# Two-layer hybrid transformer: attention, gated linear attention, convolution, dense and expert feed-forward

A Trainium2 kernel in raw Bass, and a series of changes to it. Each change is traced through the code, then its result is given.

The kernel runs two layers over 512 tokens held as eight 128-channel tiles in `xT`: a norm, an input projection, gated linear attention, softmax attention, a convolution, an output projection and a feed-forward part. Layer 0 has a dense feed-forward in two blocks, and layer 1 sums eight gated experts into `yacc`. Most weights are loaded by the sync engine into `raw`, split into a high part by the scalar engine and a low part by the vector engine, and multiplied by the tensor engine into banks of `ps`, which has eight. Every engine has its own instruction stream, and semaphores such as `split_used`, `lo_ready`, `st_ready` and `down_out` order producers and consumers. In `ffn`, the down products alternate between banks 4 and 5, and the vector add that finishes draining one raises `down_out[l]`.

## The inputs

The reference program's inputs, by name, type and shape:

~~~text
x: float32 [1, 256, 1024]
c: float32 [1, 1024]
ctx: float32 [1, 256, 1024]
c_ctx: float32 [1024]
w_mod: float32 [2, 1024, 6144]
b_mod: float32 [2, 6144]
norm1_g: float32 [2, 1024]
norm2_g: float32 [2, 1024]
w_in: float32 [2, 1024, 2848]
w_out: float32 [2, 1024, 1024]
attn_sink: float32 [2, 8]
gla_w2_f: float32 [2, 16, 256]
gla_b_f: float32 [2, 256]
gla_w2_b: float32 [2, 16, 256]
gla_b_b: float32 [2, 256]
gla_norm_g: float32 [2, 64]
conv_w: float32 [2, 3, 256]
ffn_w_gu: float32 [1, 1024, 5632]
ffn_w_down: float32 [1, 2816, 1024]
router_w: float32 [1, 1024, 8]
expert_w_gu: float32 [1, 8, 1024, 2816]
expert_w_down: float32 [1, 8, 1408, 1024]
final_norm_g: float32 [1024]
~~~

## The kernel

This version passes the check below. Parts that the changes do not touch are left out, as marked.

~~~python
from contextlib import ExitStack
import numpy as np
import concourse.bass as bass
from concourse import mybir
F32 = mybir.dt.float32
F32R = mybir.dt.float32r
I32 = mybir.dt.int32
U32 = mybir.dt.uint32
ALU = mybir.AluOpType
ACT = mybir.ActivationFunctionType
AX = mybir.AxisListType
P = 128
D = 1024
KT = D // P
CTX, LAT = 256, 256
T = CTX + LAT
NTT = T // P
EPS = 1e-6
LAYERS = 2
HEADS, HD = 8, 64
AT = HEADS * HD // P
CH = 64
NCH = T // CH
GT = 2
TAU = 16.0
FM = 16
FJ = 11
NE = 8
MODT = 6 * D // P
UNIT = KT * P
DUNIT = FJ * P
R = 5
H = 3
PROJ, OUT, BLOCK = FM + 8, KT, 2 * FJ + KT
M0 = 16
LA, LK, LQ, AK, AQ, SB, SC, SX = 0, 1, 3, 5, 6, 10, 12, 14
def build(nc, d, out):
    ctx = ExitStack()
    with ctx:
        def sb(name, shape, dt=F32, stack=ctx):
            return stack.enter_context(nc.sbuf_tensor(name, shape, dt))
# ... lines 42 to 52 left out
        reset = sb("reset", [P, T])
        iota = sb("iota", [P, NE])
        c_raw = sb("c_raw", [P, 2 * KT])
        c_act = sb("c_act", [P, 2 * KT])
        b_mod = sb("b_mod", [P, LAYERS, 2 * MODT])
        norm_g = sb("norm_g", [P, LAYERS, 2, 2 * KT])
        final_g = sb("final_g", [P, KT])
        sink = sb("sink", [P, LAYERS, HEADS])
        w2 = sb("w2", [CH, LAYERS, GT * P])
        gla_b = sb("gla_b", [P, LAYERS, 2, GT])
        gla_g = sb("gla_g", [P, LAYERS])
        conv_w = sb("conv_w", [P, LAYERS, 3, 2])
        router = sb("router", [P, KT, NE])
        mod = sb("mod", [P, LAYERS, 2 * MODT])
        gain = sb("gain", [P, LAYERS, 2, 2 * KT])
# ... lines 68 to 71 left out
        hf = sb("hf", [P, 2, T])
        negsink = sb("negsink", [P, LAYERS, HEADS])
        mx = sb("mx", [P, NTT * HEADS])
        negm = sb("negm", [P, NTT * HEADS])
        psumrow = sb("psumrow", [P, NTT * HEADS])
        esink = sb("esink", [P, HEADS])
        rden = sb("rden", [P, HEADS])
        decay = sb("decay", [P, 2, GT * NCH])
        gss = sb("gss", [P, NTT * 8])
        logits = sb("logits", [P, 2, NE])
        top = sb("top", [P, 2, 8])
        topi = sb("topi", [P, 2, 8], U32)
        topf = sb("topf", [P, 2, 8])
        gate2 = sb("gate2", [P, 2, 4])
        pick = sb("pick", [P, 2, 2, NE])
        region = ExitStack()
        hhi = sb("hhi", [P, KT, T], F32R, region)
# ... lines 89 to 96 left out
        gqb = sb("gqb", [P, GT, T])
        gkt = sb("gkt", [P, NTT, GT * P])
        region = ExitStack()
        fhi = sb("fhi", [P, FJ, T], F32R, region)
        flo = sb("flo", [P, FJ, T], F32R, region)
        sg = sb("sg", [P, 2, T], F32, region)
        yacc = sb("yacc", [P, KT, LAT], F32, region)
        cb = sb("cb", [P, NE, LAT], F32, region)
        diag = sb("diag", [P, 2, 2, P], F32, region)
        region.close()
# ... lines 107 to 114 left out
        cx = sb("cx", [P, 2, 2, LAT + 2], F32, region)
        vt = sb("vt", [P, NTT, 384], F32, region)
        gate = sb("gate", [P, NTT, 512], F32, region)
        part = ExitStack()
        state = sb("state", [P, 2, NCH + 1, GT * CH], F32, part)
        am = sb("am", [P, 2, 4 * P], F32, part)
        go = sb("go", [P, NTT, 512], F32, part)
        part.close()
        asc = sb("asc", [P, 3072], F32, region)
# ... lines 124 to 132 left out
        ps = ctx.enter_context(nc.psum_tensor("ps", [P, 8, 512], F32))
        def sem(name):
            return ctx.enter_context(nc.semaphore(name))
# ... lines 136 to 169 left out
        kt_done = sems("kt_done", LAYERS)
        kt_out = sems("kt_out", LAYERS)
        dec_ready = sems("dec_ready", LAYERS)
        u_done = sems("u_done", LAYERS)
        st_ready = sems("st_ready", LAYERS)
        at_done = sems("at_done", LAYERS)
        am_ready = sems("am_ready", LAYERS)
# ... lines 177 to 186 left out
        s_done = sems("s_done", LAYERS)
        negm_ready = sems("negm_ready", LAYERS)
        p_ready = sems("p_ready", LAYERS)
        pT_done = sems("pT_done", LAYERS)
# ... lines 191 to 206 left out
        down_done = sems("down_done", LAYERS)
        down_out = sems("down_out", LAYERS)
        swiglu_ready = sem("swiglu_ready")
        lg_done = sem("lg_done")
# ... lines 211 to 228 left out
        MODS_AFTER = [1] * 16 + [2] * 8
# ... lines 230 to 246 left out
        V_MOE = V_OUT1 + OUT
        GAP = n_before_ffn0 - V_FFN0
# ... lines 249 to 267 left out
        def _(sp):
# ... lines 269 to 278 left out
            def ffn(l, v0, blocks):
                with sp.Fori(0, blocks) as i:
                    for r in range(BLOCK):
                        src, n = block_unit(l, i, r)
                        sp.wait_ge(lo_ready, i * BLOCK + (v0 + r - R + 1))
                        slot = (v0 + GAP + r) % R
                        sp.dma_start(raw[:, slot, 0:n], src).then_inc(landed[slot], 16)
            ffn(0, V_FFN0, 2)
            for n, (src, cols, _s) in enumerate(after):
# ... lines 288 to 290 left out
                sp.dma_start(raw[:, slot, 0:cols], src).then_inc(landed[slot], 16)
            ffn(1, V_MOE, NE)
            for n in range(H):
                v = V_MOE + NE * BLOCK + n
                sp.wait_ge(lo_ready, v - R + 1)
                slot = (v + GAP) % R
                sp.dma_start(raw[:, slot, 0:UNIT], d["w_gu"][1][NE * 2 * FJ + n]).then_inc(landed[slot], 16)
            for k in range(KT):
                sp.wait_ge(out_ready, k + 1)
# ... lines 300 to 305 left out
            if i is None:
                act.wait_ge(landed[slot], 16 * (u // R + 1))
            else:
                act.wait_ge(landed[slot], i * (16 * per_iter // R) + 16 * (u // R + 1))
            if base >= H:
                act.wait_ge(split_used, vi - H + 1)
            nc.scalar.activation(whi[:, base % H, 0:cols], raw[:, slot, 0:cols], ACT.Copy).then_inc(hi_ready, 1)
        def split_lo(dve, base, per_iter, i, cols):
            vi = base if i is None else i * per_iter + base
            slot = u_of(base) % R
            dve.wait_ge(hi_ready, vi + 1)
            nc.vector.tensor_tensor(wlo[:, base % H, 0:cols], raw[:, slot, 0:cols],
                                    whi[:, base % H, 0:cols].bitcast(F32), ALU.subtract).then_inc(lo_ready, 1)
        def x_ready(eng, n, k):
            if n == 0:
                if k == 0:
                    eng.wait_ge(x_in, 16)
            elif n in (1, 3):
                eng.wait_ge(x_mixed[n // 2], k + 1)
            elif n == 2:
                eng.wait_ge(down_out[0], 1 + KT + k + 1)
            else:
                eng.wait_ge(x_last, k + 1)
        def first_col(n):
            return CTX if n >= 3 else 0
        def q_col(l):
            return CTX if l else 0
        def att_tiles(l):
            return [2, 3] if l else [2, 3, 0, 1]
        def gla_tiles(dr):
            return [0, 1, 2, 3] if dr == 0 else [1, 0, 3, 2]
        def gla_chunks(dr):
            return [0, 1] if dr == 0 else [1, 0]
        def gla_reads(l):
            return range(2 if l else 0, NTT)
        @block.tensor
        def _(pe):
            mods = [0]
            def mod_unit():
                n = mods[0]
                mods[0] += 1
# ... lines 347 to 371 left out
            def projection(l):
# ... lines 373 to 381 left out
                def tm(v, i, n, t0):
                    pe.wait_ge(lo_ready, v + 1)
                    s = v % H
                    for kk in range(2):
                        k = 2 * i + kk
                        for t in range(t0, NTT):
                            o = ps[:, 2 + t, 0:n]
                            wh, wl = whi[:, s, kk * n:(kk + 1) * n], wlo[:, s, kk * n:(kk + 1) * n]
# ... lines 390 to 396 left out
                for n, kind in enumerate(kinds):
# ... lines 398 to 402 left out
                    else:
                        if n == 14:
                            pe.wait_ge(v_out[l], NTT)
                        tm(v + n, n - 14, 512, 2 if l else 0)
                    if l == 0:
                        for _ in range(MODS_AFTER[n]):
                            mod_unit()
            def gla(l):
                reads = list(gla_reads(l))
                n_u = n_at = n_o = 0
                for dr in range(2):
                    if dr == 0:
                        pe.wait_ge(fm_out[l], 14)
                        pe.wait_ge(cx_out[l], 2)
                        pe.wait_ge(v_out[l], NTT)
                        pe.wait_ge(g_out[l], len(reads))
                    else:
                        pe.wait_ge(o_out[l], len(reads))
                    for p in range(GT):
                        nc.tensor.matmul(ps[:, 2 * dr + p, :], w2[32 * dr:32 * dr + 32, l, p * P:(p + 1) * P],
                                         la[32 * dr:32 * dr + 32, :], start=True, stop=True
                                         ).then_inc(z_done[l], 1)
                    pe.wait_ge(e_used[l], 4 * dr + 4)
                    if dr:
                        pe.wait_ge(st_ready[l], 2 * NTT)
                    for p in range(GT):
                        for t in range(NTT):
                            mm = nc.tensor.transpose(ps[:, 4 + p, t * P:(t + 1) * P], gk[:, p, t * P:(t + 1) * P],
                                                     ident[:, :])
                        mm.then_inc(kt_done[l], 1)
                    pe.wait_ge(kt_out[l], GT * (dr + 1))
                    if dr == 0 and l == 0:
                        pe.wait_ge(mod_out, 2)
                    for step, t in enumerate(gla_tiles(dr)):
                        if n_u >= 2:
                            pe.wait_ge(st_ready[l], 2 * (n_u - 1))
                        for c in range(2):
                            for p in range(GT):
                                for hh in range(2):
                                    rows = slice(CH * c, CH * c + CH)
                                    mm = nc.tensor.matmul(
                                        ps[CH * hh:CH * hh + CH, (6, 4)[n_u % 2] + c, p * CH:(p + 1) * CH],
                                        gkt[rows, t, p * P + CH * hh:p * P + CH * hh + CH],
                                        vt[rows, t, P + (2 * p + hh) * CH:P + (2 * p + hh + 1) * CH],
                                        start=True, stop=True)
# ... lines 448 to 460 left out
                        pe.wait_ge(am_ready[l], n_at)
                        pe.wait_ge(st_ready[l], 8 * dr + 2 * step + 1)
                        if n_o:
                            pe.wait_ge(o_out[l], n_o)
                        for h in range(4):
                            a = 2 * (h % 2) + h // 2
                            nc.tensor.matmul(ps[:, 2 + h % 2, h // 2 * CH:(h // 2 + 1) * CH],
                                             am[:, dr, a * P:(a + 1) * P],
                                             vt[:, t, P + h * CH:P + (h + 1) * CH], start=(h < 2), stop=False,
                                             skip_group_check=True)
                        for ci, c in enumerate(gla_chunks(dr)):
                            for h in range(4):
                                p, b = h // 2, CH * (h % 2)
                                mm = nc.tensor.matmul(
                                    ps[CH * c:CH * c + CH, 2 + h % 2, p * CH:(p + 1) * CH],
                                    gqb[b:b + CH, p, t * P + CH * c:t * P + CH * c + CH],
                                    state[b:b + CH, dr, 2 * step + ci, p * CH:(p + 1) * CH],
                                    start=False, stop=(ci == 1), skip_group_check=True)
                        mm.then_inc(o_done[l], 1)
                        n_o += 1
                pe.wait_ge(y_ready[l], 1)
                pe.wait_ge(st_ready[l], 4 * NTT)
                for f in range(GT):
                    for n, t in enumerate(reads):
                        mm = nc.tensor.transpose(ps[:, 4 + f, t * P:(t + 1) * P],
                                                 gb[:, n // 2, (n % 2) * 256 + f * P:(n % 2) * 256 + (f + 1) * P],
                                                 ident[:, :])
                    mm.then_inc(yT_done[l], 1)
            def attention(l):
                tiles = att_tiles(l)
                for j in range(AT + 1):
                    src = aq[:, j, CTX:T] if j < AT else ak[:, CTX:T]
                    mm = nc.tensor.matmul(ps[:, j // 2, (j % 2) * LAT:(j % 2) * LAT + LAT], rot[:, :], src,
                                          start=True, stop=True)
                mm.then_inc(rot_done[l], 1)
                n_items = len(tiles) * HEADS
                pe.wait_ge(rope_out[l], 1)
                pe.wait_ge(mixlo[l], GT)
                def keys(i):
                    return 4 if tiles[i // HEADS] >= 2 else 2
                def scores(i):
                    t, h = tiles[i // HEADS], i % HEADS
                    b = CH * (h % 2)
                    if i >= 3:
# ... lines 505 to 515 left out
                def pv(i):
                    h = i % HEADS
                    pe.wait_ge(pT_out[l], i + 1)
                    if h == 0 and i:
                        pe.wait_ge(osb_ready[l], i // HEADS)
                    kv = CH * (h % 2)
                    for k in range(keys(i)):
# ... lines 523 to 548 left out
            def out_projection(l):
                v0 = V_OUT1 if l else V_OUT0
                c0 = q_col(l)
                n_att = len(att_tiles(l))
                pe.wait_ge(mixlo[l], 4)
                pe.wait_ge(alo_ready[l], n_att)
                for m in range(KT):
                    v = v0 + m
                    pe.wait_ge(lo_ready, v + 1)
                    if m >= 2:
                        pe.wait_ge(x_mixed[l], m - 1)
                    fm_tile(v, ps[:, m % 2, c0:T], lambda k: hhi[:, k, c0:T], lambda k: hlo[:, k, c0:T],
                            KT).then_inc(split_used, 1)
                    if m:
                        norm_sum(2 * l + 1, m - 1)
                norm_sum(2 * l + 1, KT - 1)
            def ffn(l, v0, blocks):
                c0 = q_col(l)
                pe.wait_ge(hlo_done, KT * (2 * l + 1) + KT)
                with pe.Fori(0, blocks) as i:
                    for j in range(FJ):
                        for part in range(2):
                            r = 2 * j + part
                            v = v0 + r
                            pe.wait_ge(lo_ready, i * BLOCK + (v + 1))
                            if part == 0 and j >= 2:
                                pe.wait_ge(fh_ready[l], i * FJ + (j - 1))
                            fm_tile(v, ps[:, 2 * part + j % 2, c0:T], lambda k: hhi[:, k, c0:T],
                                    lambda k: hlo[:, k, c0:T], KT).then_inc(split_used, 1)
                    pe.wait_ge(flo_ready[l], i * FJ + FJ)
                    for m in range(KT):
                        v = v0 + 2 * FJ + m
                        pe.wait_ge(lo_ready, i * BLOCK + (v + 1))
                        if m == 0:
                            pe.wait_ge(down_out[l], i * KT + 1)
                        if m >= 2:
                            pe.wait_ge(down_out[l], i * KT + m)
                        fm_tile(v, ps[:, 4 + m % 2, c0:T], lambda k: fhi[:, k, c0:T], lambda k: flo[:, k, c0:T],
                                FJ).then_inc(split_used, 1)
            pe.wait_ge(init_done, 1)
            pe.wait_ge(const_in, 16 * N_CONST)
            for k in range(KT):
                norm_sum(0, k)
            for _ in range(M0):
                mod_unit()
            projection(0)
            gla(0)
            attention(0)
            out_projection(0)
            ffn(0, V_FFN0, 2)
            for k in range(KT):
                norm_sum(2, k)
            projection(1)
            gla(1)
            attention(1)
            out_projection(1)
            pe.wait_ge(hlo_done, KT * 3 + KT)
            for t in range(2):
                for k in range(KT):
                    for part in (hhi, hlo):
                        mm = nc.tensor.matmul(ps[:, 7, t * NE:(t + 1) * NE],
                                              part[:, k, CTX + t * P:CTX + (t + 1) * P].bitcast(F32),
                                              router[:, k, :], start=(k == 0 and part is hhi),
                                              stop=(k == KT - 1 and part is hlo))
            mm.then_inc(lg_done, 1)
            for e in range(NE):
                pe.wait_ge(diag_ready, 2 * e + 2)
                if e >= 2:
                    pe.wait_ge(cb_out, e - 1)
                nc.tensor.matmul(ps[:, 4 + e % 2, 0:LAT], ones[:, :], diag[:, e % 2, :, :], start=True,
                                 stop=True).then_inc(cb_done, 1)
            ffn(1, V_MOE, NE)
            for k in range(KT):
                norm_sum(4, k)
        @block.scalar
        def _(act):
# ... lines 625 to 684 left out
            def gla(l):
                reads = list(gla_reads(l))
                n_o = 0
                for dr in range(2):
# ... lines 689 to 714 left out
                    for p in range(GT):
                        act.wait_ge(kt_done[l], 2 * dr + p + 1)
                        if dr and p == 0:
                            act.wait_ge(u_done[l], NTT)
                        nc.scalar.activation(gkt[:, :, p * P:(p + 1) * P],
                                             ps[:, 4 + p, :].rearrange("p (t n) -> p t n", t=NTT),
                                             ACT.Copy).then_inc(kt_out[l], 1)
                    for t in gla_tiles(dr):
                        if t in reads:
# ... lines 724 to 742 left out
            def attention(l):
                tiles = att_tiles(l)
                n_items = len(tiles) * HEADS
                def keys(i):
                    return 4 if tiles[i // HEADS] >= 2 else 2
                def tail(n):
                    act.wait_ge(sk_ready[l], n + 1)
# ... lines 750 to 755 left out
                for i in range(n_items + 3):
                    if i >= 11 and i % 8 == 3:
                        tail((i - 11) // 8)
                    if i < n_items:
                        act.wait_ge(negm_ready[l], i + 1)
                        if i >= 3:
                            act.wait_ge(pT_done[l], i - 2)
# ... lines 763 to 773 left out
            def out_projection(l):
                v0 = V_OUT1 if l else V_OUT0
                if l == 0:
                    for n in range(H):
                        hi(v0 + n)
                for m in range(KT):
                    if m:
                        norm_squares(2 * l + 1, m - 1)
                    if m + H < KT:
                        hi(v0 + m + H)
                    else:
                        split_hi(act, None, v0 + m + H, None, None, UNIT)
                norm_squares(2 * l + 1, KT - 1)
                norm_scale(2 * l + 1)
                norm_hi(2 * l + 1)
            def ffn(l, v0, blocks):
                c0 = q_col(l)
                with act.Fori(0, blocks) as i:
                    for r in range(BLOCK):
                        j = r // 2
                        if r < 2 * FJ and r % 2 == 0:
                            act.wait_ge(split_used, i * BLOCK + (v0 + r + 1))
                            if j >= 2:
                                act.wait_ge(fh_ready[l], i * FJ + (j - 1))
                            nc.scalar.activation(sg[:, j % 2, c0:T], ps[:, j % 2, c0:T], ACT.Silu
                                                 ).then_inc(sg_ready[l], 1)
                        if r < 2 * FJ and r % 2 == 1:
                            act.wait_ge(fh_ready[l], i * FJ + (j + 1))
                            nc.scalar.activation(fhi[:, j, c0:T], hf[:, j % 2, c0:T], ACT.Copy
                                                 ).then_inc(fhi_ready[l], 1)
                        b = v0 + r + H
                        cols = DUNIT if 2 * FJ <= r + H < BLOCK else UNIT
                        split_hi(act, None, b, BLOCK, i, cols)
# ... lines 807 to 831 left out
            nc.scalar.activation(gate2[:, :, 1:2], gate2[:, :, 0:1], ACT.Exp).then_inc(tope_ready, 1)
            for e in range(NE):
                act.wait_ge(cb_done, e + 1)
                nc.scalar.activation(cb[:, e, :], ps[:, 4 + e % 2, 0:LAT], ACT.Copy).then_inc(cb_out, 1)
            ffn(1, V_MOE, NE)
            for k in range(KT):
                norm_squares(4, k)
            norm_scale(4)
        @block.gpsimd
        def _(pool):
# ... lines 842 to 847 left out
            def ffn(l, blocks):
                c0 = q_col(l)
                with pool.Fori(0, blocks) as i:
                    for j in range(FJ):
                        pool.wait_ge(fhi_ready[l], i * FJ + (j + 1))
                        nc.gpsimd.tensor_tensor(flo[:, j, c0:T], hf[:, j % 2, c0:T], fhi[:, j, c0:T].bitcast(F32),
                                                ALU.subtract).then_inc(flo_ready[l], 1)
# ... lines 855 to 858 left out
            norm_lo(3)
            ffn(1, NE)
        @block.vector
        def _(dve):
            V = nc.vector
# ... lines 864 to 881 left out
            def norm_apply(n):
                c0 = first_col(n)
                l, which = n // 2, n % 2
                dve.wait_ge(rs_ready, n + 1)
                for k in range(KT):
                    then(V.tensor_tensor(xn[:, k % 2, c0:T], xT[:, k, c0:T], rs[:, c0:T], ALU.mult))
                    if k >= 2:
                        dve.wait_ge(hlo_done, KT * n + k - 1)
                    for kind, a, b in kinds_of(c0):
                        sh = 2 * (3 * KT * which + k) + kind
                        ins = V.tensor_scalar(hf[:, k % 2, a:b], xn[:, k % 2, a:b],
                                              gain[:, l, which, 2 * k + kind:2 * k + kind + 1],
                                              mod[:, l, sh:sh + 1], ALU.mult, ALU.add)
                        if kind == 1:
                            ins.then_inc(hf_ready, 1)
            def projection(l):
                v0 = V_PROJ1 if l else 0
                c0 = q_col(l)
                kinds = ["f"] * 5 + ["v"] * 4 + ["f"] * 5 + ["g"] * 4 + ["f"] * 6
                f = 0
                for n, kind in enumerate(kinds):
                    if n == 8:
                        dve.wait_ge(split_used, v0 + n + 1)
                        for t in range(NTT):
                            V.tensor_copy(vt[:, t, :], ps[:, 2 + t, 0:384]).then_inc(v_out[l], 1)
                    if kind == "f":
                        if f >= SX:
                            g = f - SX
                            dve.wait_ge(split_used, v0 + n + 1)
                            dve.wait_ge(fm_out[l], SC + g + 1)
                            if g == 0:
                                then(V.memset(cx[:, :, :, :], 0.0))
                            s0 = c0 // CTX
                            V.tensor_tensor(cx[:, g, s0:2, 1:LAT + 1],
                                            ps[:, f % 2, c0:T].rearrange("p (s n) -> p s n", n=LAT),
                                            s_c[:, g, c0:T].rearrange("p (s n) -> p s n", n=LAT),
                                            ALU.mult).then_inc(cx_out[l], 1)
                        f += 1
                    if n + H < PROJ or l:
                        lo(v0 + n + H)
            def conv(l):
                c0 = q_col(l)
                s0 = c0 // CTX
                dve.wait_ge(cx_out[l], 2)
                for g in range(2):
                    y = s_c[:, g, c0:T].rearrange("p (s n) -> p s n", n=LAT)
                    then(V.tensor_scalar(y, cx[:, g, s0:2, 1:LAT + 1], conv_w[:, l, 1, g:g + 1], None, ALU.mult))
                    then(V.scalar_tensor_tensor(y, cx[:, g, s0:2, 0:LAT], conv_w[:, l, 0, g:g + 1], y,
                                                ALU.mult, ALU.add))
                    then(V.scalar_tensor_tensor(y, cx[:, g, s0:2, 2:LAT + 2], conv_w[:, l, 2, g:g + 1], y,
                                                ALU.mult, ALU.add))
                    ins = V.tensor_tensor(s_b[:, g, c0:T], s_c[:, g, c0:T], s_b[:, g, c0:T], ALU.mult)
                    if g == 0:
                        then(ins)
                ins.then_inc(conv_out[l], 1)
            def gla(l):
# ... lines 938 to 944 left out
                for dr in range(2):
# ... lines 946 to 981 left out
                    for step, t in enumerate(gla_tiles(dr)):
                        n_u = NTT * dr + step
                        if t in reads:
                            dve.wait_ge(at_done[l], n_at + 1)
# ... lines 986 to 992 left out
                        for ci, c in enumerate(gla_chunks(dr)):
                            for p in range(GT):
                                col = p * NCH + 2 * t + c
                                ins = V.scalar_tensor_tensor(
# ... lines 997 to 999 left out
                                    ps[:, (6, 4)[n_u % 2] + c, p * CH:(p + 1) * CH], ALU.mult, ALU.add)
                            ins.then_inc(st_ready[l], 1)
                            dve.wait_ge(st_ready[l], 2 * n_u + ci + 1)
                n = len(reads)
                t0 = reads[0]
                o4 = go[:, t0:NTT, :]
                sqv = gtt[:, :, :, :].rearrange("p a g t -> p (a g t)")[:, 0:512 * n]
                dve.wait_ge(o_out[l], 2 * n)
                then(V.tensor_tensor(sqv.rearrange("p (t n) -> p t n", t=n), o4, o4, ALU.mult))
                V.tensor_reduce(gss[:, 0:8 * n], sqv.rearrange("p (h n) -> p h n", n=CH), AX.X, ALU.add
                                ).then_inc(ss_ready[l], 1)
                then(V.tensor_tensor(o4, o4, gate[:, t0:NTT, :], ALU.mult))
                dve.wait_ge(grs_ready[l], 1)
                oh = o4.rearrange("p t (h n) -> p (t h) n", n=CH)
# ... lines 1014 to 1026 left out
            def attention(l):
                tiles = att_tiles(l)
                n_items = len(tiles) * HEADS
                dve.wait_ge(y_ready[l], 1)
                dve.wait_ge(yT_done[l], GT)
                dve.wait_ge(rot_done[l], 1)
                r1 = rt1.rearrange("p (j n) -> p j n", j=AT)
                r2 = rt2.rearrange("p (j n) -> p j n", j=AT)
                V.tensor_tensor(r1, aq[:, :, CTX:T], cos[:, :].rearrange("p (o n) -> p o n", o=1
                                                                        ).broadcast_to([P, AT, LAT]), ALU.mult)
                then(V.tensor_tensor(r2, ps[:, 0:2, :].rearrange("p b (j n) -> p (b j) n", j=2),
                                     sin[:, :].rearrange("p (o n) -> p o n", o=1).broadcast_to([P, AT, LAT]),
                                     ALU.mult))
                then(V.tensor_tensor(aq[:, :, CTX:T], r1, r2, ALU.add))
                then(V.tensor_tensor(rt1[:, 0:LAT], ak[:, CTX:T], cos[:, :], ALU.mult))
                then(V.tensor_tensor(rt2[:, 0:LAT], ps[:, 2, 0:LAT], sin[:, :], ALU.mult))
                V.tensor_tensor(ak[:, CTX:T], rt1[:, 0:LAT], rt2[:, 0:LAT], ALU.add).then_inc(rope_out[l], 1)
                def tail(n):
                    cols = slice(n * HEADS, (n + 1) * HEADS)
                    if n:
                        dve.wait_ge(esk_ready[l], n)
                    dve.wait_ge(negm_ready[l], (n + 1) * HEADS)
                    V.tensor_tensor(esink[:, :], sink[:, l, :], negm[:, cols], ALU.add).then_inc(sk_ready[l], 1)
                    dve.wait_ge(esk_ready[l], n + 1)
                    dve.wait_ge(p_ready[l], (n + 1) * HEADS)
                    then(V.tensor_tensor(rden[:, :], psumrow[:, cols], esink[:, :], ALU.add))
                    then(V.reciprocal(rden[:, :], rden[:, :]))
                    dve.wait_ge(pv_done[l], (n + 1) * HEADS)
                    if n:
                        dve.wait_ge(oT_done[l], n)
                    V.tensor_tensor(osb.rearrange("p (h n) -> p h n", n=HD),
                                    ps[:, 5, :].rearrange("p (h n) -> p h n", n=HD),
                                    rden[:, :].rearrange("p (h o) -> p h o", o=1).broadcast_to([P, HEADS, HD]),
                                    ALU.mult).then_inc(osb_ready[l], 1)
                    dve.wait_ge(ahi_ready[l], n + 1)
                    t = tiles[n]
                    V.tensor_tensor(hlo[:, 0:AT, t * P:(t + 1) * P],
                                    ps[:, 6, :].rearrange("p (j n) -> p j n", j=AT),
                                    hhi[:, 0:AT, t * P:(t + 1) * P].bitcast(F32), ALU.subtract
                                    ).then_inc(alo_ready[l], 1)
                for i in range(n_items):
                    if i >= 11 and i % 8 == 3:
                        tail((i - 11) // 8)
                    t, h = tiles[i // HEADS], i % HEADS
                    n_k = 4 if t >= 2 else 2
                    dve.wait_ge(s_done[l], i + 1)
# ... lines 1073 to 1076 left out
                    V.tensor_scalar(negm[:, i:i + 1], mx[:, i:i + 1], -(HD ** -0.5), negsink[:, l, h:h + 1],
                                    ALU.mult, ALU.min).then_inc(negm_ready[l], 1)
                tail(len(tiles) - 1)
            def out_projection(l):
                v0 = V_OUT1 if l else V_OUT0
                c0 = q_col(l)
                if l == 0:
                    take_mods(1, 0, MODT, 3)
                    make_gain(1, 0)
                    make_gain(1, 1)
                    for n in range(H):
                        lo(v0 + n)
                for m in range(KT):
                    dve.wait_ge(split_used, v0 + m + 1)
                    for kind, a, b in kinds_of(c0):
                        g = 2 * (2 * KT + m) + kind
                        ins = V.scalar_tensor_tensor(xT[:, m, a:b], ps[:, m % 2, a:b], mod[:, l, g:g + 1],
                                                     xT[:, m, a:b], ALU.mult, ALU.add)
                        if kind == 1:
                            ins.then_inc(x_mixed[l], 1)
                    lo(v0 + m + H, UNIT)
                norm_apply(2 * l + 1)
            def ffn(l, v0, blocks):
                c0 = q_col(l)
                dve.sem_inc(down_out[l], 1)
                with dve.Fori(0, blocks) as i:
                    for r in range(BLOCK):
                        if r < 2 * FJ and r % 2 == 1:
                            j = r // 2
                            dve.wait_ge(split_used, i * BLOCK + (v0 + r + 1))
                            dve.wait_ge(sg_ready[l], i * FJ + (j + 1))
                            if l == 0:
                                dve.wait_ge(flo_ready[l], i * FJ + (j - 1)) if j >= 2 else None
                                V.tensor_tensor(hf[:, j % 2, c0:T], ps[:, 2 + j % 2, c0:T], sg[:, j % 2, c0:T],
                                                ALU.mult).then_inc(fh_ready[l], 1)
                            else:
                                V.tensor_tensor(sg[:, j % 2, c0:T], ps[:, 2 + j % 2, c0:T], sg[:, j % 2, c0:T],
                                                ALU.mult).then_inc(swiglu_ready, 1)
                                dve.wait_ge(swiglu_ready, i * FJ + (j + 1))
                                dve.wait_ge(flo_ready[l], i * FJ + (j - 1)) if j >= 2 else None
                                V.tensor_tensor(hf[:, j % 2, c0:T], sg[:, j % 2, c0:T],
                                                cb[:, bass.ds(i, 1), :].rearrange("p a n -> p (a n)"),
                                                ALU.mult).then_inc(fh_ready[l], 1)
                        if r >= 2 * FJ:
                            m = r - 2 * FJ
                            dve.wait_ge(split_used, i * BLOCK + (v0 + r + 1))
                            if l == 0:
                                for kind, a, b in kinds_of(c0):
                                    g = 2 * (5 * KT + m) + kind
                                    ins = V.scalar_tensor_tensor(xT[:, m, a:b], ps[:, 4 + m % 2, a:b],
                                                                 mod[:, l, g:g + 1], xT[:, m, a:b],
                                                                 ALU.mult, ALU.add)
                            else:
                                ins = V.tensor_tensor(yacc[:, m, :], yacc[:, m, :], ps[:, 4 + m % 2, c0:T], ALU.add)
                            ins.then_inc(down_out[l], 1)
                        b = v0 + r + H
                        cols = DUNIT if 2 * FJ <= r + H < BLOCK else UNIT
                        split_lo(dve, b, BLOCK, i, cols)
            then(V.memset(ones[:, :], 1.0))
            V.memset(epsc[:, :], EPS).then_inc(init_done, 1)
            dve.wait_ge(const_in, 16 * N_CONST)
            then(V.tensor_scalar(negsink[:, :, :], sink[:, :, :], -1.0, None, ALU.mult))
            take_mods(0, 0, M0, 1)
            make_gain(0, 0)
            for v in range(H):
                lo(v)
            dve.wait_ge(x_in, 16)
            norm_apply(0)
            projection(0)
            take_mods(0, M0, MODT, 2)
            make_gain(0, 1)
            conv(0)
            gla(0)
            attention(0)
            out_projection(0)
            ffn(0, V_FFN0, 2)
            dve.wait_ge(down_out[0], 1 + 2 * KT)
            norm_apply(2)
            projection(1)
            conv(1)
            gla(1)
            attention(1)
            out_projection(1)
            then(V.memset(yacc[:, :, :], 0.0))
            dve.wait_ge(lg_done, 1)
            then(V.tensor_copy(logits[:, :, :], ps[:, 7, 0:2 * NE].rearrange("p (t e) -> p t e", t=2)))
            for t in range(2):
                then(V.max(top[:, t, :], logits[:, t, :]))
                then(V.max_index(topi[:, t, :], top[:, t, :], logits[:, t, :]))
            then(V.tensor_copy(topf[:, :, :], topi[:, :, :]))
            V.tensor_tensor(gate2[:, :, 0:1], top[:, :, 1:2], top[:, :, 0:1], ALU.subtract).then_inc(topd_ready, 1)
            dve.wait_ge(tope_ready, 1)
            then(V.tensor_scalar(gate2[:, :, 2:3], gate2[:, :, 1:2], 1.0, None, ALU.add))
            then(V.reciprocal(gate2[:, :, 2:3], gate2[:, :, 2:3]))
            then(V.tensor_tensor(gate2[:, :, 3:4], gate2[:, :, 1:2], gate2[:, :, 2:3], ALU.mult))
            for t in range(2):
                for w in range(2):
                    then(V.tensor_scalar(pick[:, t, w, :], iota[:, :], topf[:, t, w:w + 1],
                                         gate2[:, t, 2 + w:3 + w], ALU.is_equal, ALU.mult))
                then(V.tensor_tensor(pick[:, t, 0, :], pick[:, t, 0, :], pick[:, t, 1, :], ALU.add))
            for e in range(NE):
                if e >= 2:
                    dve.wait_ge(cb_done, e - 1)
                for t in range(2):
                    V.tensor_scalar(diag[:, e % 2, t, :], ident[:, :], pick[:, t, 0, e:e + 1], None,
                                    ALU.mult).then_inc(diag_ready, 1)
            dve.wait_ge(cb_out, NE)
            ffn(1, V_MOE, NE)
            for m in range(KT):
                if m == 0:
                    dve.wait_ge(down_out[1], 1 + NE * KT)
                g = 2 * (5 * KT + m) + 1
                V.scalar_tensor_tensor(xT[:, m, CTX:T], yacc[:, m, :], mod[:, 1, g:g + 1], xT[:, m, CTX:T],
                                       ALU.mult, ALU.add).then_inc(x_last, 1)
            dve.wait_ge(rs_ready, 4 + 1)
            for k in range(KT):
                then(V.tensor_tensor(xn[:, k % 2, CTX:T], xT[:, k, CTX:T], rs[:, CTX:T], ALU.mult))
                V.tensor_scalar(outT[:, k, :], xn[:, k % 2, CTX:T], final_g[:, k:k + 1], None,
                                ALU.mult).then_inc(out_ready, 1)
CONST_NAMES = ["ident", "rot", "cos", "sin", "amask", "gmask", "reset", "iota", "b_mod", "norm_g", "final_g",
               "sink", "w2", "gla_b", "gla_g", "conv_w", "router"]
N_CONST = len(CONST_NAMES)
def CONSTS(locals_):
    return [(n, locals_[n]) for n in CONST_NAMES]
def _constants():
    p = np.arange(P)
    f32 = np.float32
    rot = np.zeros((P, P), f32)
    for m in range(P):
        if m % HD < HD // 2:
            rot[m + HD // 2, m] = -1.0
# ... lines 1208 to 1218 left out
    gmask = np.stack([np.tile(same & (s <= t), (1, 4)), np.tile(same & (s >= t), (1, 4))], 1).astype(np.int32)
    reset = np.broadcast_to((np.arange(T) % CH != 0).astype(f32), (P, T))
    return dict(ident=np.eye(P, dtype=f32), rot=rot, cos=np.cos(ang), sin=np.sin(ang), amask=amask, gmask=gmask,
                reset=reset, iota=np.broadcast_to(np.arange(NE, dtype=f32), (P, NE)))
def _units(w, n):
    k, cols = w.shape
    return w.reshape(k // P, P, cols // n, n).transpose(2, 1, 0, 3).reshape(cols // n, P, k // P * n)
def _layout(a):
# ... lines 1227 to 1237 left out
    pair = [h for j in range(AT) for h in (j, AT + j)]
    o["sink"] = np.broadcast_to(f["attn_sink"][:, pair], (P, LAYERS, HEADS))
    fm, tv, tg, wo, w2 = [], [], [], [], []
    for l in range(LAYERS):
        w = f["w_in"][l]
        z = np.zeros((D, 16), w.dtype)
        la = np.concatenate([w[:, 2048:2064], z, w[:, 2064:2080], z, np.zeros((D, 64), w.dtype)], 1)
        aq = w[:, 0:512].reshape(D, HEADS, HD)[:, pair].reshape(D, 512)
        fm.append(_units(np.concatenate([la, w[:, 1024:1280], w[:, 768:1024], w[:, 512:640], aq,
                                         w[:, 2080:2848]], 1), P))
# ... lines 1248 to 1250 left out
        wout = f["w_out"][l]
        wo.append(_units(np.concatenate([wout[0:512].reshape(HEADS, HD, D)[pair].reshape(512, D), wout[512:]], 0),
                         P))
        z = np.zeros((16, GT * P), w.dtype)
# ... lines 1255 to 1259 left out
    o["gla_g"] = np.stack([np.tile(f["gla_norm_g"][l], 2) for l in range(LAYERS)], 1)
    o["conv_w"] = np.stack([f["conv_w"][l].reshape(3, 2, P).transpose(2, 0, 1) for l in range(LAYERS)], 1)
    o["router"] = f["router_w"][0].reshape(KT, P, NE).transpose(1, 0, 2)
    def gate_up(w):
        k, n = w.shape
        return _units(w, P).reshape(2, n // 2 // P, P, UNIT).transpose(1, 0, 2, 3).reshape(n // P, P, UNIT)
    o["w_gu0"] = gate_up(f["ffn_w_gu"][0])
    o["w_dn0"] = np.concatenate([_units(f["ffn_w_down"][0][b * DUNIT:(b + 1) * DUNIT], P) for b in range(2)], 0)
    gu = [gate_up(f["expert_w_gu"][0, e]) for e in range(NE)]
    o["w_gu1"] = np.concatenate(gu + [np.zeros((H, P, UNIT), gu[0].dtype)], 0)
    o["w_dn1"] = np.concatenate([_units(f["expert_w_down"][0, e], P) for e in range(NE)], 0)
    return o
def kernel(**inputs):
# ... lines 1273 to 1276 left out
    for name, a in _layout(inputs).items():
        a = np.ascontiguousarray(a)
        arrays[f"in_{name}"] = a
        aps[name] = nc.dram_tensor(f"in_{name}", a.shape, mybir.dt.from_np(a.dtype), kind="ExternalInput").ap()
    aps["w_gu"] = [aps["w_gu0"], aps["w_gu1"]]
    aps["w_dn"] = [aps["w_dn0"], aps["w_dn1"]]
    out = nc.dram_tensor("out", (P, KT, LAT), F32, kind="ExternalOutput").ap()
# ... lines 1284 to 1287 left out
~~~

## The check

Each version is built for the chip and then run in the instruction-level simulator with its race detector on. The run must end, and the outputs must be finite and agree with the reference within bounds. A version can fail by a data race (a PSUM bank conflict among them), a semaphore race, a deadlock, NaN or inf, wrong values, a read of memory that it has not written, or a refusal by the build. The simulator fills memory that was never written with NaN and refuses most reads of bytes that still belong to an earlier tile.

## Change 1, to the kernel above

~~~diff
--- before.py
+++ after.py
@@ -1150,7 +1150,7 @@
             attention(0)
             out_projection(0)
             ffn(0, V_FFN0, 2)
-            dve.wait_ge(down_out[0], 1 + 2 * KT)
+            dve.wait_ge(down_out[0], 2 * KT)
             norm_apply(2)
             projection(1)
             conv(1)
@@ -1184,7 +1184,7 @@
             ffn(1, V_MOE, NE)
             for m in range(KT):
                 if m == 0:
-                    dve.wait_ge(down_out[1], 1 + NE * KT)
+                    dve.wait_ge(down_out[1], NE * KT)
                 g = 2 * (5 * KT + m) + 1
                 V.scalar_tensor_tensor(xT[:, m, CTX:T], yacc[:, m, :], mod[:, 1, g:g + 1], xT[:, m, CTX:T],
                                        ALU.mult, ALU.add).then_inc(x_last, 1)
~~~

The two vector-engine waits on `down_out` that follow `ffn(0, V_FFN0, 2)` and `ffn(1, V_MOE, NE)` each ask for one count less, while the initial `sem_inc` stays. Two things are to be checked: whether the last add into `xT[:, KT - 1, :]` completes before `norm_apply(2)` reads it, and whether the last add into `yacc[:, KT - 1, :]` completes before the final `scalar_tensor_tensor` reads it.

In layer 0 `down_out[0]` gets one from `dve.sem_inc(down_out[l], 1)` and one per `m` in two blocks, 17 in all. The wait for 16 passes with the add into `xT[:, 7, :]` still open. `norm_apply(2)` then waits for `rs_ready` to reach 3. `rs` is the scale over all eight tiles, summed by `norm_sum(2, k)`, and `x_ready` gates tile 7 at 1 + 8 + 7 + 1 = 17, so this read stays ordered.

In layer 1 the total is 1 + 64 = 65. `NE * KT` is 64, reached by the add for `m = 6` of the last expert. The add into `yacc[:, 7, :]` is uncounted. After it come one `split_lo`, whose `hi_ready` wait depends on weight loads and matmul counts and not on that add, and the final loop, which waits only at `m == 0`. The read of `yacc[:, 7, :]` at `m = 7` therefore has no semaphore behind its write.

The Trainium skill, "VectorE: DVE Perf Modes", found that one intervening instruction removes the stale read; eight stand here, so that measurement gives no sign of harm on a chip. The race detector still meets an unordered read.

Verdict: it fails with a data race.

Result: the version failed with a data race.

~~~text
RaceCondition: Single-core race (core 0)
READ(yacc) without proper synchronization with prior op WRITE(yacc) which is DVE instruction #1157, but this READ is only synchronized with DVE instructions through #1155.
Prior Instruction I-9746 : DVE TensorTensor wait:S[split_used]>=R[DVE_tmp_9729] out=[dt.float32@yacc_set+1792:[[2048, 128], [1, 256]]] in=[dt.float32@yacc_set+1792:[[2048, 128], [1, 256]], dt.float32@ps_set+2816:[[4096, 128], [1, 256]]] op=AluOpType.add  update:S[down_out1]++1
[cut]
~~~

## Change 2, to the kernel above

~~~diff
--- before.py
+++ after.py
@@ -323,7 +323,7 @@
             elif n in (1, 3):
                 eng.wait_ge(x_mixed[n // 2], k + 1)
             elif n == 2:
-                eng.wait_ge(down_out[0], 1 + KT + k + 1)
+                eng.wait_ge(down_out[0], KT + k + 1)
             else:
                 eng.wait_ge(x_last, k + 1)
         def first_col(n):
@@ -580,9 +580,9 @@
                         v = v0 + 2 * FJ + m
                         pe.wait_ge(lo_ready, i * BLOCK + (v + 1))
                         if m == 0:
-                            pe.wait_ge(down_out[l], i * KT + 1)
+                            pe.wait_ge(down_out[l], i * KT)
                         if m >= 2:
-                            pe.wait_ge(down_out[l], i * KT + m)
+                            pe.wait_ge(down_out[l], i * KT + (m - 1))
                         fm_tile(v, ps[:, 4 + m % 2, c0:T], lambda k: fhi[:, k, c0:T], lambda k: flo[:, k, c0:T],
                                 FJ).then_inc(split_used, 1)
             pe.wait_ge(init_done, 1)
@@ -1098,7 +1098,6 @@
                 norm_apply(2 * l + 1)
             def ffn(l, v0, blocks):
                 c0 = q_col(l)
-                dve.sem_inc(down_out[l], 1)
                 with dve.Fori(0, blocks) as i:
                     for r in range(BLOCK):
                         if r < 2 * FJ and r % 2 == 1:
@@ -1150,7 +1149,7 @@
             attention(0)
             out_projection(0)
             ffn(0, V_FFN0, 2)
-            dve.wait_ge(down_out[0], 1 + 2 * KT)
+            dve.wait_ge(down_out[0], 2 * KT)
             norm_apply(2)
             projection(1)
             conv(1)
@@ -1184,7 +1183,7 @@
             ffn(1, V_MOE, NE)
             for m in range(KT):
                 if m == 0:
-                    dve.wait_ge(down_out[1], 1 + NE * KT)
+                    dve.wait_ge(down_out[1], NE * KT)
                 g = 2 * (5 * KT + m) + 1
                 V.scalar_tensor_tensor(xT[:, m, CTX:T], yacc[:, m, :], mod[:, 1, g:g + 1], xT[:, m, CTX:T],
                                        ALU.mult, ALU.add).then_inc(x_last, 1)
~~~

The initial `sem_inc` on `down_out[l]` is removed, and each printed wait on `down_out` asks for one count less. Two things are to be checked: whether earlier readers of banks 4 and 5 of `ps` finish before the first block's down matmuls write there, and whether each lowered threshold in `x_ready`, the tensor `ffn` and the vector engine still counts the add it guards.

At `i = 0`, `m = 0` the wait `pe.wait_ge(down_out[l], i * KT)` asks for 0. Shortly before it stands `pe.wait_ge(flo_ready[l], i * FJ + FJ)`, 11 GpSimd subtractions. Each follows `fhi_ready`, which follows `fh_ready`, raised by the vector engine's `hf` products inside `ffn`. That engine's reads of `ps[:, 5, :]` in `attention` are ordered sooner: they make `osb`, which the tensor engine transposes into bank 6; the subtraction from bank 6 that raises `alo_ready[l]` first waits for `ahi_ready[l]`, raised once the transposed tile's high part is made, and in `out_projection` the tensor engine waits for `alo_ready[l]` to reach `n_att`. In layer 1 the scalar engine's `cb` copies read banks 4 and 5; `dve.wait_ge(cb_out, NE)` precedes `ffn(1, V_MOE, NE)`, so the `fh_ready[l]` to `flo_ready[l]` chain covers them.

Without the `sem_inc`, every count is an add. At `m >= 2` the threshold `i * KT + (m - 1)` counts adds 0 to `m - 2`, the last being the one that read the same bank. At `m == 0` of a later block, `i * KT` counts all earlier adds, which also covers `m = 1`. `x_ready` asks `KT + k + 1`, which includes block 1's add for tile `k`. The vector engine asks 16 = 2 × 8 and 64 = 8 × 8. Every guarded add is counted.

Verdict: it passes the check.

Result: the version passed the check.

## Change 3, on top of change 2

~~~diff
--- before.py
+++ after.py
@@ -479,7 +479,6 @@
                         mm.then_inc(o_done[l], 1)
                         n_o += 1
                 pe.wait_ge(y_ready[l], 1)
-                pe.wait_ge(st_ready[l], 4 * NTT)
                 for f in range(GT):
                     for n, t in enumerate(reads):
                         mm = nc.tensor.transpose(ps[:, 4 + f, t * P:(t + 1) * P],
~~~

The tensor engine's wait for `st_ready[l]` to reach `4 * NTT` is removed from before the last transposes of `gla`, leaving the `y_ready[l]` wait. Two things are to be checked: whether `y_ready[l]` is raised only after the last `state` update has read banks 4 and 5 of `ps`, and whether the scalar engine's copies from those banks into `gkt` have finished by then.

The transposes write `ps[:, 4 + f, ...]`, banks 4 and 5. The last `state` step has `n_u = 7`, so it reads banks `4 + c`; the second direction takes chunks `[1, 0]`, and update 16 reads bank 4. In the same turn the vector engine executes `dve.wait_ge(st_ready[l], 2 * n_u + ci + 1)`, which is 2 * 7 + 1 + 1 = 16. Past it that engine waits for `o_out[l]` to reach `2 * n`, squares and reduces `o4` to raise `ss_ready[l]`, multiplies `o4` by `gate` and waits for `grs_ready[l]`. `gb`, the operand that `y_ready[l]` guards, is the normalised, gated output, and so rests on that later work. `y_ready[l]` therefore follows update 16 and all 15 before it.

The `gkt` copies read `ps[:, 4 + p, :]` and raise `kt_out[l]` once each, two per direction. In the second direction the tensor engine itself passes `pe.wait_ge(kt_out[l], GT * (dr + 1))`, which asks for 4, before it issues that direction's state matmuls. All four copies have finished long before the last transposes, so both banks are free.

Verdict: it passes the check.

Result: the version passed the check.
